# A change to a kernel

A Trainium2 kernel in Tile for eight cores. Each change is traced through the code before it is run; then its result is given, and at the end why.

## The inputs

From the reference program:

~~~python
D_MODEL = 2048
BATCH = 1
SEQ = 512
DEPTH = 1
GRID_W = 64
CTX_LEN = 256
MLA_HEADS = 8
MLA_NOPE = 128
MLA_ROPE = 64
MLA_QK_DIM = MLA_NOPE + MLA_ROPE
MLA_V = 128
MLA_Q_RANK = 512
MLA_KV_RANK = 256
NA_HEADS = 8
NA_HEAD_DIM = 128
NA_KH = 8
NA_KW = 16
MLA_OUT = MLA_HEADS * MLA_V
NA_WIDTH = NA_HEADS * NA_HEAD_DIM
MIX_WIDTH = MLA_OUT + NA_WIDTH
IN_MLA = MLA_Q_RANK + MLA_KV_RANK + MLA_ROPE
IN_WIDTH = IN_MLA + 3 * NA_WIDTH
N_EXPERTS = 16
EC_CAPACITY_FACTOR = 2
D_EXPERT = 1024
ROPE_THETA = 10000.0
EPS = 1e-6
Q_BLOCK = 128
N_MOD = 6
MLA_SCALE = MLA_QK_DIM ** -0.5
NA_SCALE = NA_HEAD_DIM ** -0.5
kernel_name = "hybrid_mla_natten_ec_moe_dit"
_drawn_inputs = setup_float32
def setup_float32(seed: int = 0) -> dict:
    key = jax.random.key(0)
    ks = jax.random.split(key, 32)
    f32 = jnp.float32
    D = D_MODEL
    def nrm(k, shape, scale):
        return jax.random.normal(k, shape, f32) * scale
    def gain(k, shape):
        return 1.0 + 0.02 * jax.random.normal(k, shape, f32)
    return {
        "x": nrm(ks[0], (BATCH, SEQ, D), 1.0),
        "c": nrm(ks[1], (BATCH, D), 1.0),
        "ctx": nrm(ks[2], (BATCH, CTX_LEN, D), 1.0),
        "c_ctx": nrm(ks[3], (D,), 1.0),
        "w_mod": nrm(ks[4], (DEPTH, D, N_MOD * D), 0.5 * D ** -0.5),
        "b_mod": nrm(ks[5], (DEPTH, N_MOD * D), 0.01),
        "g_norm1": gain(ks[6], (DEPTH, D)),
        "w_in": nrm(ks[7], (DEPTH, D, IN_WIDTH), D ** -0.5),
        "g_qa": gain(ks[8], (DEPTH, MLA_Q_RANK)),
        "w_qb": nrm(ks[9], (DEPTH, MLA_Q_RANK, MLA_HEADS * MLA_QK_DIM), MLA_Q_RANK ** -0.5),
        "g_kva": gain(ks[10], (DEPTH, MLA_KV_RANK)),
        "w_kvb": nrm(ks[11], (DEPTH, MLA_KV_RANK, MLA_HEADS * (MLA_NOPE + MLA_V)), MLA_KV_RANK ** -0.5),
        "g_q_mla": gain(ks[12], (DEPTH, MLA_QK_DIM)),
        "g_k_mla": gain(ks[13], (DEPTH, MLA_QK_DIM)),
        "g_q_na": gain(ks[14], (DEPTH, NA_HEAD_DIM)),
        "g_k_na": gain(ks[15], (DEPTH, NA_HEAD_DIM)),
        "rpb_na": nrm(ks[16], (DEPTH, NA_HEADS, 2 * NA_KH - 1, 2 * NA_KW - 1), 0.1),
        "g_out_mla": gain(ks[17], (DEPTH, MLA_OUT)),
        "g_out_na": gain(ks[18], (DEPTH, NA_WIDTH)),
        "w_out": nrm(ks[19], (DEPTH, MIX_WIDTH, D), MIX_WIDTH ** -0.5),
        "g_norm2": gain(ks[20], (DEPTH, D)),
        "w_router": nrm(ks[21], (DEPTH, D, N_EXPERTS), D ** -0.5),
        "w_gate": nrm(ks[22], (DEPTH, N_EXPERTS, D, D_EXPERT), D ** -0.5),
        "w_up": nrm(ks[23], (DEPTH, N_EXPERTS, D, D_EXPERT), D ** -0.5),
        "w_down": nrm(ks[24], (DEPTH, N_EXPERTS, D_EXPERT, D), D_EXPERT ** -0.5),
    }
def setup_float32(seed=0):
    import zlib
    import numpy as np
    out = dict(_drawn_inputs(seed))
    spreads = {}
    factors = {'b_mod': 3.359,
     'g_norm1': 8.0,
     'g_qa': 8.0,
     'g_kva': 8.0,
     'g_q_mla': 8.0,
     'g_k_mla': 8.0,
     'g_q_na': 8.0,
     'g_k_na': 8.0,
     'rpb_na': 8.0,
     'g_out_mla': 8.0,
     'g_out_na': 8.0,
     'g_norm2': 8.0}
    for name, (base, spread) in spreads.items():
        noise = np.random.default_rng([zlib.crc32(name.encode()), seed]).standard_normal(out[name].shape)
        drawn = base * np.exp(spread * noise) if base else spread * noise
        out[name] = __import__('jax').numpy.asarray(drawn.astype(out[name].dtype))
    for name, factor in factors.items():
        out[name] = (out[name] * factor).astype(out[name].dtype)
    return out
def setup_inputs():
    return {k: jnp.asarray(v).astype(jnp.bfloat16) for k, v in setup_float32(0).items()}
~~~

## The kernel

This version passes the check below.

~~~python
import numpy as np
import ml_dtypes
import concourse.bass as bass
from concourse import mybir
BF = mybir.dt.bfloat16
H = mybir.dt.float16
F32 = mybir.dt.float32
A = mybir.AluOpType
AF = mybir.ActivationFunctionType
AX = mybir.AxisListType.X
EPS = 1e-6
ALL = ("core_a", "core_b", "hbm")
GRP = [list(range(8))]
def input_shard_spec():
    return {
        "w_qb": (None, None, ALL),
        "w_kvb": (None, None, ALL),
        "rpb_na": (None, ALL, None, None),
        "g_out_mla": (None, ALL),
        "g_out_na": (None, ALL),
        "w_out": (None, None, ALL),
        "g_norm2": (None, ALL),
        "w_router": (None, ALL, None),
        "w_gate": (None, ALL, None, None),
        "w_up": (None, ALL, None, None),
        "w_down": (None, ALL, None, None),
    }
def _tables():
    p = np.arange(128)
    inv = 10000.0 ** (-np.arange(16, dtype=np.float64) / 16)
    f = p % 32
    r = np.arange(8)
    c = np.arange(64)
    isrow = (f < 16)[:, None]
    ar = np.where(isrow, r[None, :] * inv[f % 16][:, None], 0.0)
    ac = np.where(isrow, 0.0, c[None, :] * inv[f % 16][:, None])
    def ab(fn, sign):
        a = np.where(isrow, fn(ar) * sign, 0.0)
        b = np.where(isrow, 0.0, fn(ac) * sign)
        return np.concatenate([a, b], axis=1)
    one = np.ones((128, 1))
    quarter = (p // 32)[:, None]
    qs = np.where(quarter < 2, 1.0, np.where(quarter == 2, -1.0, 1.0))
    tq = np.where(quarter < 2, ab(np.cos, one), ab(np.sin, qs))
    tk1 = ab(np.cos, one)
    tk2 = ab(np.sin, np.where(quarter == 0, 1.0, -1.0))
    rope = np.concatenate([tq, tk1, tk2], axis=1).astype(np.float32)
    rq, cq = p // 16, p % 16
    mask = np.zeros((128, 10, 128), np.float32)
    col = 0
    for b in range(4):
        cqv = 16 * b + 15 - cq
        cs = np.clip(cqv - 8, 0, 48)
        for d in (-1, 0, 1):
            if not 0 <= b + d < 4:
                continue
            ck = 16 * (b + d) + p % 16
            ok = (ck[None, :] >= cs[:, None]) & (ck[None, :] < cs[:, None] + 16)
            mask[:, col, :] = np.where(ok, 0.0, -1e30)
            col += 1
    selm = np.zeros((8, 128, 2, 16), np.float32)
    selr = np.zeros((8, 16, 2, 128), np.float32)
    for k in range(8):
        for j in range(2):
            selm[k, :, j, 2 * k + j] = 1.0
            selr[k, 2 * k + j, j, :] = 1.0
    return rope, mask.reshape(128, 1280).astype(ml_dtypes.bfloat16), selm.reshape(8 * 128, 32), selr.reshape(8 * 16, 256)
class _Mem:
    SIZE = {BF: 2, H: 2, F32: 4}
    def __init__(self, pool, total):
        self.pool, self.holes, self.used = pool, [(0, total)], {}
    def alloc(self, shape, dt, name, top=False):
        n = self.SIZE[dt]
        for s in shape[1:]:
            n *= s
        n = (n + 63) // 64 * 64
        fits = [h for h in self.holes if h[1] - h[0] >= n]
        if not fits:
            raise MemoryError(f"{name} {n} {self.holes}")
        a, b = fits[-1] if top else fits[0]
        i = self.holes.index((a, b))
        off = b - n if top else a
        self.holes[i:i + 1] = [h for h in ((a, off), (off + n, b)) if h[1] > h[0]]
        t = self.pool.tile(shape, dt, name=name, offset=off)
        self.used[t.tensor.name] = (off, off + n)
        return t
    def fits(self, n, spare=0):
        return any(b - a >= n for a, b in self.holes) and sum(b - a for a, b in self.holes) >= n + spare
    def free(self, *tiles):
        for t in tiles:
            self.holes.append(self.used.pop(t.tensor.name))
        self.holes.sort()
        out = []
        for a, b in self.holes:
            if out and out[-1][1] == a:
                out[-1] = (out[-1][0], b)
            else:
                out.append((a, b))
        self.holes = out
def kernel(tc, ins, outs):
    nc = tc.nc
    out = outs[0]
    rope_d, mask_d, selm_d = [nc.inline_tensor(a, name=n) for a, n in zip(_tables(), ("ropec", "maskc", "selmc"))]
    pid = nc.sync.partition_id()
    x, ctx, w_in, w_mod = ins["x"], ins["ctx"], ins["w_in"], ins["w_mod"]
    sync_dep = mybir.DependencyInfo(mybir.DependencyClass.Sync, mybir.DependencyReason.DATA)
    with tc.sbuf_pool(name="all", bufs=1, reuse_waits="tile") as G, tc.tile_pool(name="dram", bufs=1, space=bass.MemoryType.DRAM) as DR, tc.psum_pool(name="ps", bufs=1) as PS:
        mem = _Mem(G, 206 * 1024)
        gt, free = mem.alloc, mem.free
        def b1(dt=F32, n=512):
            return PS.tile([128, n], dt, name="b1", tag="b1", bufs=2)
        def bl(dt=F32, n=512):
            return PS.tile([128, n], dt, name="bl", tag="bl", bufs=2)
        def b2(n=1024):
            return PS.tile([128, n], F32, name="b2", tag="b2", bufs=2)
        def after(ins_, dep):
            tc.add_manual_dep(ins_.ins, dep.ins.name, sync_dep, reason="order of the loads")
            return ins_
        line = []
        def queue(d):
            if len(line) >= 4:
                after(d, line[-4])
            line.append(d)
            return d
        every_mod = gt([128, 8, 8], F32, "every_mod")
        every_h = [gt([128, 8, 4, 96], H, f"every_h{q}") for q in range(4)]
        every_p = gt([128, 8, 768], H, "every_p")
        every_on = gt([128, 8, 260], F32, "every_on")
        every_om = gt([128, 8, 260], F32, "every_om")
        every_l = gt([128, 8, 84], F32, "every_l")
        every_r = gt([128, 8, 8], H, "every_r")
        xsT = gt([128, 8, 2, 128], H, "xsT")
        shared = [every_mod, *every_h, every_p, every_on, every_om, every_l, every_r, xsT]
        prmA = gt([128, 128], BF, "prmA")
        prmB = gt([128, 128], BF, "prmB")
        nc.vector.memset(prmA[:], 0.0)
        nc.vector.memset(prmB[:], 0.0)
        bm = ins["b_mod"]
        nc.scalar.dma_start(out=prmA[0:16, :], in_=ins["c"][0, :].rearrange("(a b) -> a b", b=128))
        nc.scalar.dma_start(out=prmA[16:32, :], in_=ins["c_ctx"][:].rearrange("(a b) -> a b", b=128))
        nc.scalar.dma_start(out=prmA[36:52, :], in_=ins["g_norm1"][0, :].rearrange("(a b) -> a b", b=128))
        wq_s = gt([128, 4, 192], BF, "wq_s")
        wkv_s = gt([128, 2, 256], BF, "wkv_s")
        ropec = gt([128, 216], F32, "ropec_s")
        maskt = gt([128, 1280], BF, "maskt")
        nc.scalar.dma_start(out=wq_s[:], in_=ins["w_qb"][0].rearrange("(k p) c -> p k c", p=128))
        nc.gpsimd.dma_start(out=maskt[:], in_=mask_d[:, :])
        nc.gpsimd.dma_start(out=wkv_s[:], in_=ins["w_kvb"][0].rearrange("(k p) c -> p k c", p=128))
        nc.gpsimd.dma_start(out=ropec[:], in_=rope_d[:, :])
        xt = gt([96, 2048], BF, "xt")
        wm = [gt([128, 16, 256], BF, f"wm{ch}") for ch in range(2)]
        for ch in range(2):
            nc.sync.dma_start(out=prmA[32 + 2 * ch:34 + 2 * ch, :], in_=bm[0, bass.ds(pid * 256 + 2048 * ch, 256)].rearrange("(a b) -> a b", b=128))
        nc.sync.dma_start(out=xt[0:64, :], in_=x[0, bass.ds(pid * 64, 64), :])
        nc.sync.dma_start(out=xt[64:96, :], in_=ctx[0, bass.ds(pid * 32, 32), :])
        def load_mod(ch, t, k0, k1):
            return nc.sync.dma_start(out=t[:, k0:k1, :], in_=w_mod[0, 128 * k0:128 * k1, bass.ds(pid * 256 + 2048 * ch, 256)].rearrange("(k p) c -> p k c", p=128))
        for k in (0, 8):
            for ch in range(2):
                load_mod(ch, wm[ch], k, k + 8)
        wi = gt([128, 16, 512], BF, "wi")
        def load_wi(i, k0=0, k1=16):
            off = (0, 832, 832 + 1024, 832 + 2048)[i]
            return nc.sync.dma_start(out=wi[:, k0:k1, 128 * i:128 * i + 128], in_=w_in[0, 128 * k0:128 * k1, bass.ds(pid * 128 + off, 128)].rearrange("(k p) c -> p k c", p=128))
        load_wi(0, 0, 8)
        nc.gpsimd.dma_start(out=prmB[16:20, :], in_=ins["g_qa"][0, :].rearrange("(a b) -> a b", b=128))
        nc.gpsimd.dma_start(out=prmB[20:22, :], in_=ins["g_kva"][0, :].rearrange("(a b) -> a b", b=128))
        for i, nm in ((0, "g_q_mla"), (1, "g_k_mla")):
            g = ins[nm]
            nc.gpsimd.dma_start(out=prmB[22 + i:23 + i, :], in_=g[:, 0:128])
            nc.gpsimd.dma_start(out=prmB[24 + i:25 + i, 0:64], in_=g[:, 128:192])
        for i, nm in enumerate(("g_q_na", "g_k_na")):
            nc.gpsimd.dma_start(out=prmB[26 + i:27 + i, :], in_=ins[nm][:, :])
        for i, nm in enumerate(("g_out_mla", "g_out_na")):
            nc.sync.dma_start(out=prmB[28 + i:29 + i, :], in_=ins[nm][:, :])
        padt = gt([15, 64], BF, "padt")
        nc.vector.memset(padt[:], 0.0)
        nc.sync.dma_start(out=padt[:, 16:47], in_=ins["rpb_na"][0, 0])
        padd = DR.tile([15, 64], BF, name="padd")
        nc.sync.dma_start(out=padd[:], in_=padt[:])
        idi = gt([128, 128], F32, "idi")
        idb = gt([128, 128], BF, "idb")
        flipb = gt([128, 128], BF, "flipb")
        idh = gt([128, 128], H, "idh")
        ddh = gt([128, 128], H, "ddh")
        ddt = gt([128, 2, 128], H, "ddt")
        idf = gt([128, 128], F32, "idf")
        ones_b = gt([128, 128], BF, "ones_b")
        cst = gt([128, 8], F32, "cst")
        iotaE = gt([128, 64, 16], H, "iotaE")
        thr = gt([128, 4, 512], BF, "thr")
        tid = gt([128, 512], F32, "tid")
        tdx = gt([128, 4, 128], F32, "tdx")
        tcol = gt([128, 4], F32, "tcol")
        nc.gpsimd.iota(idi[:], pattern=[[1, 128]], base=0, channel_multiplier=-1, allow_small_or_imprecise_dtypes=True)
        nc.vector.tensor_scalar(idb[:], idi[:], 0.0, None, A.is_equal)
        nc.vector.tensor_scalar(idh[:], idi[:], 0.0, None, A.is_equal)
        nc.vector.tensor_scalar(idf[:], idi[:], 0.0, None, A.is_equal)
        nc.vector.tensor_scalar(ddt[:, 0, :], idi[:], 64.0, None, A.is_equal)
        nc.vector.tensor_scalar(ddt[:, 1, :], idi[:], -64.0, None, A.is_equal)
        nc.vector.tensor_tensor(out=ddh[:], in0=ddt[:, 0, :], in1=ddt[:, 1, :], op=A.add)
        nc.vector.tensor_tensor(out=ddh[:], in0=ddh[:], in1=idh[:], op=A.add)
        nc.gpsimd.iota(idi[:], pattern=[[1, 128]], base=-127, channel_multiplier=1, allow_small_or_imprecise_dtypes=True)
        nc.vector.tensor_scalar(flipb[:], idi[:], 0.0, None, A.is_equal)
        nc.vector.memset(ones_b[:], 1.0)
        for i, v in enumerate((EPS, EPS * EPS, float(np.log(192.0 ** -0.5)), float(np.log(128.0 ** -0.5)), 0.0)):
            nc.vector.memset(cst[:, i:i + 1], v)
        eps_c, eps2_c, ls192, ls128, zero_c = (cst[:, i:i + 1] for i in range(5))
        nc.gpsimd.iota(tid[:].rearrange("p (b r c) -> p b r c", b=4, r=8), pattern=[[16, 4], [64, 8], [1, 16]], base=0, channel_multiplier=0, allow_small_or_imprecise_dtypes=True)
        nc.gpsimd.iota(iotaE[:], pattern=[[1, 64], [0, 16]], base=0, channel_multiplier=0, allow_small_or_imprecise_dtypes=True)
        for b in range(4):
            nc.vector.scalar_tensor_tensor(out=tdx[:, b], in0=tid[:, 128 * b:128 * b + 128], scalar=1.0, in1=idf[:], op0=A.mult, op1=A.mult, accum_out=tcol[:, b:b + 1])
            nc.vector.tensor_scalar(thr[:, b, :], tid[:], tcol[:, b:b + 1], -2e-38, A.is_lt, A.mult)
        free(tid, tdx, tcol)
        def rsq(o, i, scale, eps, lbias, tmp):
            nc.scalar.activation(tmp, i, AF.Ln, bias=eps, scale=scale)
            nc.scalar.activation(o, tmp, AF.Exp, bias=lbias, scale=-0.5)
        colA = gt([128, 128], F32, "colA")
        colB = gt([128, 128], F32, "colB")
        rows = gt([1, 6, 256], BF, "rows")
        selm = gt([128, 2, 16], F32, "selm")
        x_own = gt([128, 4, 256], BF, "x_own")
        wr = gt([128, 2, 16], BF, "wr")
        gate1 = gt([128, 256], F32, "gate1")
        sh2 = gt([128, 256], F32, "sh2")
        a2 = gt([128, 256], F32, "a2")
        gate2 = gt([128, 256], F32, "gate2")
        qa_c, kva_c = colB[:, 16:20], colB[:, 20:22]
        gqn, gkn, gqr, gkr, gqna, gkna, gom, gon = (colB[:, i:i + 1] for i in range(22, 30))
        experts = []
        pend = [("w_gate", j, c) if i == 0 else ("w_up", j, c) for j in range(2) for c in range(4) for i in range(2)]
        pend += [("w_down", j, c) for c in range(4) for j in range(2)]
        pend = [(*e, h_) for e in pend for h_ in range(4)]
        loaded = {}
        def prefetch(n, spare=0):
            print("PF", len(pend), sum(b - a for a, b in mem.holes))
            for _ in range(n):
                if not pend or not mem.fits(2048, spare):
                    return
                nm, j, c, h_ = pend.pop(0)
                if nm == "w_down":
                    t = gt([128, 2, 512], BF, f"e_{nm}{j}{c}{h_}", top=True)
                    src = ins[nm][0, j, 256 * h_:256 * h_ + 256, 512 * c:512 * c + 512]
                else:
                    t = gt([128, 4, 256], BF, f"e_{nm}{j}{c}{h_}", top=True)
                    src = ins[nm][0, j, 512 * h_:512 * h_ + 512, 256 * c:256 * c + 256]
                queue(nc.sync.dma_start(out=t[:], in_=src.rearrange("(k p) f -> p k f", p=128)))
                loaded.setdefault((nm, j, c), []).append(t)
        with tc.collective(replica_groups=GRP, shared_outs=[t[:] for t in shared], sems=len(shared)) as cc:
            sems = {t.tensor.name: s for t, s in zip(shared, cc.sems)}
            def bcast(dst, src, **kw):
                s = sems[dst.tensor.name]
                cc.remote_dma_broadcast_einops(dst[:], src, remote_sem=s, **kw)
                trig = cc.last_trigger
                cc.wait_inc(s, 16, acquire=[dst[:]])
                return trig
            sc = gt([128, 32], H, "sc")
            pt = b1(BF, 128)
            nc.tensor.transpose(pt[:, 0:32], prmA[0:32, :], idb[0:32, 0:32])
            sil = nc.scalar.activation(sc[:], pt[:, 0:32], AF.Silu)
            pre = nc.scalar.preload_act_table_set("natural_log_exp_and_others")
            after(pre, sil)
            scr = gt([96, 2048], BF, "scr")
            rst = gt([128, 4], F32, "rst")
            sqx = nc.scalar.activation(scr[:], xt[:], AF.Square, accum_out=rst[0:96, 0:1])
            after(sqx, pre)
            rsq(rst[0:96, 2:3], rst[0:96, 0:1], 1.0 / 2048, eps_c[0:96], zero_c[0:96], rst[0:96, 1:2])
            dg = gt([96, 96], H, "dg")
            nc.vector.tensor_scalar(dg[:], idh[0:96, 0:96], rst[0:96, 2:3], None, A.mult)
            pm = [b2(), b2()]
            mods = []
            for k0 in (0, 8):
                for ch in range(2):
                    for t in range(2):
                        mods.append(None)
                        for k in range(k0, k0 + 8):
                            mm = nc.tensor.matmul(pm[ch][:, 512 * t:512 * t + 2], wm[ch][:, k, 128 * t:128 * t + 128], sc[:, k::16], start=k == 0, stop=k == 15)
                        mods[-1] = mm
            pt = b1(BF, 128)
            nc.tensor.transpose(pt[:], prmA[:], idb[:])
            nc.vector.tensor_copy(colA[:], pt[:])
            modp = gt([128, 8], F32, "modp")
            for ch in range(2):
                nc.vector.tensor_tensor(out=modp[:, 4 * ch:4 * ch + 4].rearrange("p (t l) -> p t l", l=2), in0=pm[ch][:].rearrange("p (t l) -> p t l", t=2)[:, :, 0:2], in1=colA[:, 32 + 2 * ch:34 + 2 * ch].unsqueeze(2).to_broadcast([128, 2, 2]), op=A.add)
            t_mod = bcast(every_mod, modp[:], repeat="R p f -> S p R f")
            after(load_wi(0, 8, 16), mods[-1])
            free(*wm)
            a1 = gt([128, 16, 2], F32, "a1")
            sh1 = gt([128, 16, 2], F32, "sh1")
            ev = every_mod[:].rearrange("p r (c t l) -> p r c t l", c=2, t=2)
            for l in range(2):
                nc.vector.tensor_copy(sh1[:, :, l].rearrange("p (r t) -> p r t", t=2), ev[:, :, 0, :, l])
                nc.vector.scalar_tensor_tensor(out=a1[:, :, l].rearrange("p (r t) -> p r t", t=2), in0=ev[:, :, 1, :, l], scalar=1.0, in1=colA[:, 36:52].rearrange("p (r t) -> p r t", t=2), op0=A.add, op1=A.mult)
            hx = gt([128, 16, 96], H, "hx")
            hf = gt([128, 16, 96], F32, "hf")
            t_h = []
            for q in range(4):
                tl = b1(F32, 384)
                for k in range(4):
                    kk = 4 * q + k
                    nc.tensor.matmul(tl[:, 96 * k:96 * k + 96], xt[:, 128 * kk:128 * kk + 128], dg[:], start=True, stop=True)
                tv = tl[:].rearrange("p (k t) -> p k t", k=4)
                ks = slice(4 * q, 4 * q + 4)
                for l, (u, v) in enumerate(((0, 64), (64, 96))):
                    nc.vector.tensor_tensor(out=hf[:, ks, u:v], in0=tv[:, :, u:v], in1=a1[:, ks, l:l + 1].to_broadcast([128, 4, v - u]), op=A.mult)
                    nc.vector.tensor_tensor(out=hx[:, ks, u:v], in0=hf[:, ks, u:v], in1=sh1[:, ks, l:l + 1].to_broadcast([128, 4, v - u]), op=A.add)
                t_h.append(bcast(every_h[q], hx[:, ks, :], repeat="R p k f -> S p R k f"))
            free(xt, scr, hf, dg, hx, prmA, idi, ddt)
            after(load_wi(2), t_h[2])
            pt = b1(BF, 128)
            nc.tensor.transpose(pt[:], prmB[:], idb[:])
            nc.vector.tensor_copy(colB[:], pt[:])
            nc.vector.tensor_copy(colB[64:96, 24:26], colB[32:64, 24:26])
            nc.vector.tensor_copy(colB[96:128, 24:26], colB[0:32, 24:26])
            free(prmB)
            def hl(k):
                return every_h[k // 4][:, :, k % 4, 0:64].rearrange("p r (b c) -> p b r c", c=16)
            def hc(k):
                return every_h[k // 4][:, :, k % 4, 64:96]
            bias3 = gt([128, 8, 48], BF, "bias3")
            pa = padd[:]
            for r in range(8):
                src = bass.AP(tensor=pa.tensor, offset=pa.offset + r * 64, ap=[[1, 16], [64, 8], [1, 48]])
                nc.sync.dma_start(out=bias3[16 * r:16 * r + 16, :, :], in_=src)
            pp, pk, pq = b2(768), b2(768), bl()
            def proj(dst, w0, k, with_ctx):
                mm = nc.tensor.matmul(dst[:, 0:512].rearrange("p (b r c) -> p b r c", b=4, r=8), wi[:, k, w0:w0 + 128], hl(k), start=k == 0, stop=k == 15)
                if with_ctx:
                    mm2 = nc.tensor.matmul(dst[:, 512:768].rearrange("p (r c) -> p r c", r=8), wi[:, k, w0:w0 + 128], hc(k), start=k == 0, stop=k == 15)
                    return mm, mm2
            for q in range(4):
                for k in range(4 * q, 4 * q + 4):
                    lastp = proj(pp, 0, k, True)[1]
            p_own = gt([128, 768], H, "p_own")
            p_cp = nc.vector.tensor_copy(p_own[:, 0:512], pp[:, 0:512])
            nc.scalar.copy(p_own[:, 512:768], pp[:, 512:768])
            t_p = bcast(every_p, p_own[:], repeat="R p f -> S p R f")
            with tc.issue_after(p_cp.ins):
                wq = gt([128, 4, 256], H, "wq")
                wkv = gt([128, 2, 256], H, "wkv")
                for k in range(4):
                    g = qa_c[:, k:k + 1]
                    nc.vector.tensor_scalar(wq[:, k, 0:192], wq_s[:, k, :], g, None, A.mult)
                    nc.vector.tensor_scalar(wq[:, k, 192:224], wq_s[:, k, 160:192], g, None, A.mult)
                    nc.vector.tensor_scalar(wq[:, k, 224:256], wq_s[:, k, 128:160], g, None, A.mult)
                for k in range(2):
                    nc.vector.tensor_scalar(wkv[:, k, :], wkv_s[:, k, :], kva_c[:, k:k + 1], None, A.mult)
                tq = gt([128, 512], F32, "tq")
                tk1 = gt([128, 512], F32, "tk1")
                tk2 = gt([128, 512], F32, "tk2")
                for i, (t, gcol) in enumerate(((tq, gqr), (tk1, gkr), (tk2, gkr))):
                    o = 72 * i
                    t4 = t[:].rearrange("p (b r c) -> p b r c", b=4, r=8)
                    for b in range(4):
                        nc.vector.tensor_tensor(out=t4[:, b], in0=ropec[:, o:o + 8].unsqueeze(2).to_broadcast([128, 8, 16]), in1=ropec[:, o + 8 + 16 * b:o + 24 + 16 * b].unsqueeze(1).to_broadcast([128, 8, 16]), op=A.add)
                    nc.vector.tensor_scalar(t[:], t[:], gcol, None, A.mult)
                gqk = gt([128, 1], F32, "gqk")
                nc.vector.tensor_tensor(out=gqk[:], in0=gqn, in1=gkn, op=A.mult)
                nab = gt([128, 1280], BF, "nab")
                col = 0
                for b in range(4):
                    d0, d1 = (0 if b else 1), (3 if b < 3 else 2)
                    n = (d1 - d0) * 128
                    nc.vector.tensor_tensor(out=nab[:, col:col + n].rearrange("p (d r c) -> p d r c", r=8, c=16), in0=maskt[:, col:col + n].rearrange("p (d r c) -> p d r c", r=8, c=16), in1=bias3[:].rearrange("p r (d c) -> p d r c", c=16)[:, d0:d1], op=A.add)
                    col += n
                free(wq_s, wkv_s, maskt, bias3, padt)
            def later_mod(chs):
                for ch in chs:
                    wm.append(gt([128, 16, 256], BF, f"wm{ch}"))
                    for k in (0, 8):
                        queue(after(load_mod(ch, wm[ch], k, k + 8), t_p))
            queue(after(load_wi(1), t_p))
            queue(after(load_wi(3), t_p))
            later_mod((2, 3))
            wo = gt([128, 16, 256], BF, "wo")
            wos = ins["w_out"][0].rearrange("(k p) c -> p k c", p=128)
            for k in (8, 0):
                queue(after(nc.sync.dma_start(out=wo[:, k:k + 8, :], in_=wos[:, k:k + 8, :]), t_p))
            for ch in range(2, 6):
                nc.sync.dma_start(out=rows[:, ch - 2, :], in_=bm[0:1, bass.ds(pid * 256 + 2048 * ch, 256)])
            nc.sync.dma_start(out=rows[:, 4, :], in_=ins["g_norm2"][:, :])
            nc.sync.dma_start(out=selm[:], in_=selm_d[bass.ds(pid * 128, 128), :].rearrange("p (j e) -> p j e", j=2))
            nc.sync.dma_start(out=wr[:], in_=ins["w_router"][0].rearrange("(m p) e -> p m e", p=128))
            for r in range(8):
                nc.sync.dma_start(out=x_own[16 * r:16 * r + 16, :, :], in_=x[0, 64 * r:64 * r + 64, bass.ds(pid * 256, 256)].rearrange("(b c) d -> c b d", b=4))
            for k in range(16):
                for mm_ in proj(pk, 256, k, True):
                    if k == 0:
                        after(mm_, lastp)
            kn_f = gt([128, 768], F32, "kn_f")
            sq = gt([128, 2, 768], BF, "sq")
            nc.vector.tensor_copy(kn_f[:], pk[:])
            nc.scalar.activation(sq[:, 1, :], kn_f[:], AF.Square)
            halves = ((0, 512), (512, 768))
            lnt = gt([128, 768], F32, "lnt")
            evp = every_p
            kpe = evp[0:64, 6, :]
            skv = gt([128, 2, 768], BF, "skv")
            sqp = gt([128, 4, 512], BF, "sqp")
            spe = gt([64, 768], BF, "spe")
            lnq = gt([128, 512], F32, "lnq")
            nc.vector.tensor_tensor(out=skv[:], in0=evp[:, 4:6, :], in1=evp[:, 4:6, :], op=A.mult)
            nc.vector.tensor_tensor(out=sqp[:], in0=evp[:, 0:4, 0:512], in1=evp[:, 0:4, 0:512], op=A.mult)
            nc.scalar.activation(spe[:], kpe, AF.Square)
            kk = gt([128, 768], H, "kk")
            nc.gpsimd.tensor_tensor(out=kk[0:64, 0:512], in0=kpe[:, 0:512], in1=tk1[0:64, :], op=A.mult)
            nc.gpsimd.tensor_tensor(out=kk[64:96, 0:512], in0=evp[32:64, 6, 0:512], in1=tk2[32:64, :], op=A.mult)
            nc.gpsimd.tensor_tensor(out=kk[96:128, 0:512], in0=evp[0:32, 6, 0:512], in1=tk2[0:32, :], op=A.mult)
            nc.gpsimd.tensor_scalar(kk[0:64, 512:768], kpe[:, 512:768], gkr[0:64], None, A.mult)
            nc.gpsimd.memset(kk[64:128, 512:768], 0.0)
            zq = b2(1024)
            for i in range(2):
                for k in range(4):
                    nc.tensor.matmul(zq[:, 512 * i:512 * i + 512], wq[:, k, 128 * i:128 * i + 128], evp[:, k, 0:512], start=k == 0, stop=k == 3)
            pmk = [b1(), b1(F32, 256)]
            for h_, (u, v) in zip(pmk, halves):
                for k in range(2):
                    nc.tensor.matmul(h_[:], ones_b[:], skv[:, k, u:v], start=k == 0, stop=k == 1)
            zk = b2(768)
            for (u, v) in halves:
                for k in range(2):
                    nc.tensor.matmul(zk[:, u:v], wkv[:, k, 0:128], evp[:, 4 + k, u:v], start=k == 0, stop=k == 1)
            rkv = gt([128, 768], F32, "rkv")
            for h_, (u, v) in zip(pmk, halves):
                nc.scalar.activation(lnt[:, u:v], h_[:], AF.Ln, bias=eps_c, scale=1.0 / 256)
            nc.scalar.activation(rkv[:], lnt[:], AF.Exp, scale=-0.5)
            szq = gt([128, 2, 512], BF, "szq")
            nc.scalar.activation(szq[:, 0, :], zq[:, 0:512], AF.Square)
            nc.scalar.activation(szq[0:64, 1, :], zq[0:64, 512:1024], AF.Square)
            zku = gt([128, 768], F32, "zku")
            nc.vector.tensor_tensor(out=zku[:], in0=zk[:], in1=rkv[:], op=A.mult)
            sz = gt([128, 768], BF, "sz")
            nc.scalar.activation(sz[:], zku[:], AF.Square)
            ps1 = b2(768)
            for (u, v) in halves:
                nc.tensor.matmul(ps1[:, u:v], ones_b[0:64, :], spe[:, u:v], start=True, stop=False)
                nc.tensor.matmul(ps1[:, u:v], ones_b[:], sz[:, u:v], start=False, stop=True)
            qz = gt([128, 2, 512], F32, "qz")
            nc.vector.tensor_tensor(out=qz[:, 1, :], in0=zq[:, 512:1024], in1=tq[:], op=A.mult)
            nc.vector.tensor_scalar(qz[:, 0, :], zq[:, 0:512], gqk[:], None, A.mult)
            sq_ps = bl()
            nc.tensor.matmul(sq_ps[:], ones_b[:], szq[:, 0, :], start=True, stop=False)
            nc.tensor.matmul(sq_ps[:], ones_b[0:64, :], szq[0:64, 1, :], start=False, stop=True)
            scq = bl()
            for k in range(4):
                nc.tensor.matmul(scq[:], ones_b[:], sqp[:, k, :], start=k == 0, stop=k == 3)
            scq_s = gt([128, 512], F32, "scq_s")
            nc.scalar.activation(scq_s[:], scq[:], AF.Copy, scale=EPS * 192.0 / 512.0)
            nc.vector.tensor_tensor(out=scq_s[:], in0=scq_s[:], in1=sq_ps[:], op=A.add)
            rqm = gt([128, 512], F32, "rqm")
            rsq(rqm[:], scq_s[:], 1.0 / 192, eps2_c, ls192, lnq[:])
            rk_m = gt([128, 768], F32, "rk_m")
            rsq(rk_m[:], ps1[:], 1.0 / 192, eps_c, zero_c, lnt[:])
            qm = gt([128, 2, 512], H, "qm")
            km = gt([128, 2, 768], H, "km")
            kr = b2(768)
            for (u, v) in halves:
                nc.tensor.matmul(kr[:, u:v], ddh[:], kk[:, u:v], start=True, stop=True)
            nc.gpsimd.tensor_tensor(out=qm[:, 1, :], in0=qz[:, 1, :], in1=rqm[:], op=A.mult)
            nc.vector.tensor_tensor(out=qm[:, 0, :], in0=qz[:, 0, :], in1=rqm[:], op=A.mult)
            nc.vector.tensor_tensor(out=km[:, 0, :], in0=zku[:], in1=rk_m[:], op=A.mult)
            nc.vector.tensor_tensor(out=km[:, 1, :], in0=kr[:], in1=rk_m[:], op=A.mult)
            rvp = b1(F32, 8)
            for t in range(6):
                for k in range(2):
                    nc.tensor.matmul(rvp[:, t:t + 1], skv[:, k, 128 * t:128 * t + 128], ones_b[:, 0:1], start=k == 0, stop=k == 1)
            rv = gt([128, 2, 8], F32, "rv")
            rsq(rv[:, 1, 0:6], rvp[:, 0:6], 1.0 / 256, eps_c, zero_c, rv[:, 0, 0:6])
            pvm = b2(768)
            for t in range(6):
                for k in range(2):
                    nc.tensor.matmul(pvm[:, 128 * t:128 * t + 128], evp[:, 4 + k, 128 * t:128 * t + 128], wkv[:, k, 128:256], start=k == 0, stop=k == 1)
            vm = gt([128, 6, 128], H, "vm")
            nc.vector.tensor_tensor(out=vm[:], in0=pvm[:].rearrange("p (t d) -> p t d", t=6), in1=rv[:, 1, 0:6].unsqueeze(2).to_broadcast([128, 6, 128]), op=A.mult)
            for k in range(16):
                proj(pq, 128, k, False)
            vn = gt([128, 6, 128], H, "vn")
            qn_f = gt([128, 512], F32, "qn_f")
            nc.scalar.copy(qn_f[:], pq[:])
            nc.scalar.activation(sq[:, 0, 0:512], qn_f[:], AF.Square)
            qnT = gt([128, 512], H, "qnT")
            knT = gt([128, 768], H, "knT")
            rq = gt([128, 512], F32, "rq")
            rk = gt([128, 768], F32, "rk")
            ssq = b1()
            nc.tensor.matmul(ssq[:], ones_b[:], sq[:, 0, 0:512], start=True, stop=True)
            ssk = b2(768)
            for (u, v) in halves:
                nc.tensor.matmul(ssk[:, u:v], ones_b[:], sq[:, 1, u:v], start=True, stop=True)
            rsq(rq[:], ssq[:], 1.0 / 128, eps_c, ls128, lnt[:, 0:512])
            rsq(rk[:], ssk[:], 1.0 / 128, eps_c, zero_c, lnt[:])
            nc.vector.scalar_tensor_tensor(out=qnT[:], in0=qn_f[:], scalar=gqna, in1=rq[:], op0=A.mult, op1=A.mult)
            nc.vector.scalar_tensor_tensor(out=knT[:], in0=kn_f[:], scalar=gkna, in1=rk[:], op0=A.mult, op1=A.mult)
            scb = gt([128, 16, 64], H, "scb")
            nc.gpsimd.tensor_copy(scb[:], sc[:, 0:16].unsqueeze(2).to_broadcast([128, 16, 64]))
            def mod_late(pair, dsts):
                pb = bl(F32, 256)
                for h_, i in enumerate(pair):
                    nc.tensor.matmul(pb[64 * h_:64 * h_ + 64, :], ones_b[0:1, 0:64], rows[:, i, :], start=True, stop=False, skip_group_check=True)
                for k in range(16):
                    for h_, i in enumerate(pair):
                        nc.tensor.matmul(pb[64 * h_:64 * h_ + 64, :], scb[:, k, :], wm[2 + i][:, k, :], start=False, stop=k == 15, skip_group_check=True)
                for h_, (i, dst) in enumerate(zip(pair, dsts)):
                    src = pb[64 * h_:64 * h_ + 64, :]
                    if i == 2:
                        for o in range(2):
                            nc.vector.scalar_tensor_tensor(out=dst[64 * o:64 * o + 64, :], in0=src, scalar=1.0, in1=g2b[64 * h_:64 * h_ + 64, :], op0=A.add, op1=A.mult)
                    else:
                        nc.vector.tensor_copy(dst[0:64, :], src)
                        nc.scalar.copy(dst[64:128, :], src)
            g2b = gt([128, 256], F32, "g2b")
            pg = b1(F32, 256)
            nc.tensor.matmul(pg[:], ones_b[0:1, :], rows[:, 4, :], start=True, stop=True)
            nc.vector.tensor_copy(g2b[:], pg[:])
            free(every_p, sqp, skv, spe, rkv, zku, rk_m, sz, kk, tk1, tk2, tq, wq, wkv, szq, scq_s, rqm, qz, lnq, rv)
            later_mod((4, 5))
            prefetch(120, 22000)
            st = gt([128, 8, 3], F32, "st")
            Pb = [gt([128, 768], H, f"P{i}") for i in range(3)]
            Pt = [gt([128, 768], H, f"Pt{i}") for i in range(3)]
            sob = gt([128, 512], BF, "so")
            turn = [0]
            def soft(i, S, P, n):
                nm, sm, ri = st[:, i, 0:1], st[:, i, 1:2], st[:, i, 2:3]
                nc.vector.tensor_reduce(out=nm, in_=S, axis=AX, op=A.max, negate=True)
                nc.scalar.activation(P[:, 0:n], S, AF.Exp, bias=nm, accum_out=sm)
                nc.vector.reciprocal(out=ri, in_=sm)
                nc.vector.tensor_scalar(P[:, 0:n], P[:, 0:n], ri, None, A.mult)
            def finish(oT, gcol, dstt, every):
                nc.scalar.activation(sob[:], oT[:], AF.Square)
                nc.vector.tensor_scalar(dstt[:, 0:256].bitcast(H), oT[:], gcol, None, A.mult)
                sp = b1(F32, 4)
                for b in range(4):
                    nc.tensor.matmul(sp[:, b:b + 1], sob[:, 128 * b:128 * b + 128], ones_b[:, 0:1], start=True, stop=True)
                nc.vector.tensor_copy(dstt[:, 256:260], sp[:])
                return bcast(every, dstt[:], repeat="R p f -> S p R f")
            def attend(i, S, l0, vals, oT, b):
                n = 768 - l0
                w = turn[0] % 3
                turn[0] += 1
                P, pts = Pb[w], Pt[w]
                soft(i, S[:, l0:768], P, n)
                nb = n // 128
                tp = b1(H, 1024)
                for j in range(nb):
                    nc.tensor.transpose(tp[:, 128 * j:128 * j + 128], P[:, 128 * j:128 * j + 128], idh[:])
                (nc.vector.tensor_copy if i % 2 else nc.scalar.copy)(pts[:, 0:n], tp[:, 0:n])
                for j in range(nb):
                    nc.tensor.matmul(oT[:, 128 * b:128 * b + 128], vals[j], pts[:, 128 * j:128 * j + 128], start=j == 0, stop=j == nb - 1)
            on_s = gt([128, 260], F32, "on_s")
            om_s = gt([128, 260], F32, "om_s")
            col = 0
            sh2h = gt([128, 256], H, "sh2h")
            s2T = gt([128, 2, 128], H, "s2T")
            vnT = gt([128, 768], H, "vnT")
            def vproj(u, v, f, pv, k0, k1):
                for k in range(k0, k1):
                    o = pv[:, 0:v - u].rearrange("p (b r c) -> p b r c", b=4, r=8) if u == 0 else pv[:, 0:v - u].rearrange("p (r c) -> p r c", r=8)
                    nc.tensor.matmul(o, wi[:, k, 384:512], f(k), start=k == 0, stop=k == 15)
                if k1 == 16:
                    nc.scalar.copy(vnT[:, u:v], pv[:, 0:v - u])
            def mscore(b):
                S = b2(768)
                for (u, v) in halves:
                    for i in range(2):
                        nc.tensor.matmul(S[:, u:v], qm[:, i, 128 * b:128 * b + 128], km[:, i, u:v], start=i == 0, stop=i == 1)
                return S
            vmt = [vm[:, j, :] for j in range(6)]
            Ss = [mscore(0), mscore(1)]
            mod_late((0, 1), (gate1, sh2))
            for k in range(16):
                nc.gpsimd.tensor_tensor(out=wo[:, k, :].bitcast(H), in0=wo[:, k, :], in1=gate1[:], op=A.mult)
            pv = bl()
            omT = bl()
            free(*wm[2:4])
            prefetch(120, 22000)
            vproj(0, 512, hl, pv, 0, 8)
            attend(4, Ss[0], 0, vmt, omT, 0)
            Ss.append(mscore(2))
            vproj(0, 512, hl, pv, 8, 16)
            attend(5, Ss[1], 0, vmt, omT, 1)
            Ss.append(mscore(3))
            pv1 = bl()
            vproj(512, 768, hc, pv1, 0, 16)
            attend(6, Ss[2], 0, vmt, omT, 2)
            nc.vector.tensor_copy(sh2h[:], sh2[:])
            tp2 = b1(H, 1024)
            for m in range(2):
                nc.tensor.transpose(tp2[:, 128 * m:128 * m + 128], sh2h[:, 128 * m:128 * m + 128], idh[:])
            nc.vector.tensor_copy(s2T[:].rearrange("p m t -> p (m t)"), tp2[:, 0:256])
            tpv = b1(H, 1024)
            for t in range(6):
                nc.tensor.transpose(tpv[:, 128 * t:128 * t + 128], vnT[:, 128 * t:128 * t + 128], idh[:])
            nc.vector.tensor_copy(vn[:].rearrange("p t d -> p (t d)"), tpv[:, 0:768])
            attend(7, Ss[3], 0, vmt, omT, 3)
            t_om = finish(omT, gom, om_s, every_om)
            free(vnT, wi, *every_h)
            prefetch(120, 24000)
            onT = bl()
            for b in range(4):
                k0, k1 = max(b - 1, 0), min(b + 2, 4)
                n = (k1 - k0) * 128
                S = b2(768)
                l0 = 512 - n
                nc.tensor.matmul(S[:, l0:512], qnT[:, 128 * b:128 * b + 128], knT[:, 128 * k0:128 * k1], start=True, stop=False)
                nc.tensor.matmul(S[:, l0:512], flipb[:], nab[:, col:col + n], start=False, stop=True)
                nc.tensor.matmul(S[:, 512:768], qnT[:, 128 * b:128 * b + 128], knT[:, 512:768], start=True, stop=True)
                col += n
                if b == 2:
                    mod_late((2, 3), (a2, gate2))
                attend(b, S, l0, [vn[:, kk_, :] for kk_ in list(range(k0, k1)) + [4, 5]], onT, b)
            t_on = finish(onT, gon, on_s, every_on)
            wr2 = gt([128, 2, 16], H, "wr2")
            a2c = gt([128, 2], F32, "a2c")
            pa2 = b1(F32, 256)
            for m in range(2):
                nc.tensor.matmul(pa2[:, 128 * m:128 * m + 128], a2[:, 128 * m:128 * m + 128], idf[:], start=True, stop=True)
                nc.vector.tensor_copy(a2c[:, m:m + 1], pa2[:, 128 * m:128 * m + 1])
                nc.vector.tensor_scalar(wr2[:, m, :], wr[:, m, :], a2c[:, m:m + 1], None, A.mult)
            free(*wm[4:], g2b, scb, qnT, knT, vn, vm, qm, km, qn_f, kn_f, sq, rq, rk, lnt, nab, st, sob, *Pb, *Pt)
            prefetch(120, 34000)
            x1 = gt([128, 4, 256], H, "x1")
            z = gt([128, 4, 256], F32, "z")
            aff = gt([128, 4, 16], F32, "aff")
            rank16 = gt([128, 4, 16], H, "rank16")
            rs = gt([128, 3, 4], F32, "rs")
            rsl = gt([128, 2, 4], F32, "rsl")
            rab = gt([128, 2, 4], F32, "rab")
            lg = gt([128, 84], F32, "lg")
            zT = gt([128, 2, 512], H, "zT")
            tmp = gt([128, 4, 256], F32, "tmp")
            x1q = gt([128, 4, 256], BF, "x1q")
            def inv(i, e):
                nc.vector.reduce_sum(out=rs[:, i, :], in_=e[:, :, 256:260].rearrange("p r b -> p b r"), axis=AX)
                rsq(rab[:, i, :], rs[:, i, :], 1.0 / 1024, eps_c, zero_c, rsl[:, i, :])
            def merge(i, e):
                res = []
                for b in range(4):
                    if b % 2 == 0:
                        p_ = (b1, bl)[i]()
                    o = p_[:, 256 * (b % 2):256 * (b % 2) + 256]
                    for k in range(8):
                        nc.tensor.matmul(o, e[:, k, 64 * b:64 * b + 64].bitcast(H), wo[:, 8 * i + k, :].bitcast(H), start=k == 0, stop=k == 7)
                    res.append(o)
                return res
            inv(0, every_om)
            for b, pa in enumerate(merge(0, every_om)):
                nc.vector.scalar_tensor_tensor(out=tmp[:, b, :], in0=pa, scalar=rab[:, 0, b:b + 1], in1=x_own[:, b, :], op0=A.mult, op1=A.add)
            inv(1, every_on)
            for b, pa in enumerate(merge(1, every_on)):
                nc.vector.scalar_tensor_tensor(out=x1[:, b, :], in0=pa, scalar=rab[:, 1, b:b + 1], in1=tmp[:, b, :], op0=A.mult, op1=A.add)
                nc.scalar.activation(x1q[:, b, :], x1[:, b, :], AF.Square, accum_out=lg[:, 64 + b:65 + b])
                tpz = b2()[:, 0:512].bitcast(H)
                for m in range(2):
                    nc.tensor.transpose(tpz[:, 128 * m:128 * m + 128], x1[:, b, 128 * m:128 * m + 128], idh[:])
                nc.scalar.copy(zT[:, :, 128 * b:128 * b + 128], tpz[:, 0:256].rearrange("p (m t) -> p m t", m=2))
            pl = b1(F32, 128)
            for b in range(4):
                for m in range(2):
                    nc.tensor.matmul(pl[:, 16 * b:16 * b + 16], zT[:, m, 128 * b:128 * b + 128], wr2[:, m, :], start=m == 0, stop=m == 1)
            for m in range(2):
                nc.tensor.matmul(pl[:, 64:80], s2T[:, m, :], wr[:, m, :], start=m == 0, stop=m == 1)
            nc.vector.tensor_copy(lg[:, 0:64], pl[:, 0:64])
            nc.vector.tensor_copy(lg[:, 68:84], pl[:, 64:80])
            for b in range(4):
                nc.gpsimd.tensor_tensor(out=z[:, b, :], in0=x1[:, b, :], in1=a2[:], op=A.mult)
            t_l = bcast(every_l, lg[:], repeat="R p f -> S p R f")
            free(wo, every_on, every_om, on_s, om_s, tmp, zT, s2T, sh2h, x1q)
            Pm = gt([128, 4, 64, 16], H, "Pm")
            h2 = gt([128, 4, 256], H, "h2")
            h2f = z
            xo = gt([128, 2, 1024], H, "xo")
            tot = gt([128, 84], F32, "tot")
            r2 = gt([128, 4], F32, "r2")
            lo = gt([128, 4, 16], F32, "lo")
            mx = gt([128, 3, 4], F32, "mx")
            own = gt([128, 2, 4], F32, "own")
            ownt = gt([128, 2, 4, 16], F32, "ownt")
            rnk = gt([128, 4, 2], F32, "rnk")
            rnh = gt([128, 8], H, "rnh")
            junk = gt([128, 512], BF, "junk")
            Po = gt([128, 4, 2, 64], F32, "Po")
            gsl = gt([128, 1], F32, "gsl")
            prefetch(120, 0)
            nc.vector.reduce_sum(out=tot[:], in_=every_l[:].rearrange("p r f -> p f r"), axis=AX)
            rsq(r2[:], tot[:, 64:68], 1.0 / 2048, eps_c, zero_c, rs[:, 2, :])
            for b in range(4):
                nc.vector.scalar_tensor_tensor(out=lo[:, b, :], in0=tot[:, 16 * b:16 * b + 16], scalar=r2[:, b:b + 1], in1=tot[:, 68:84], op0=A.mult, op1=A.add)
            nc.vector.tensor_reduce(out=mx[:, 0, :], in_=lo[:], axis=AX, op=A.max)
            nc.vector.tensor_tensor(out=lo[:], in0=lo[:], in1=mx[:, 0, :].unsqueeze(2).to_broadcast([128, 4, 16]), op=A.subtract)
            nc.scalar.activation(lo[:], lo[:], AF.Exp)
            nc.vector.reduce_sum(out=mx[:, 1, :], in_=lo[:], axis=AX)
            nc.vector.reciprocal(out=mx[:, 2, :], in_=mx[:, 1, :])
            nc.vector.tensor_tensor(out=aff[:], in0=lo[:], in1=mx[:, 2, :].unsqueeze(2).to_broadcast([128, 4, 16]), op=A.mult)
            for j in range(2):
                nc.vector.tensor_tensor(out=ownt[:, j], in0=aff[:], in1=selm[:, j, :].unsqueeze(1).to_broadcast([128, 4, 16]), op=A.mult)
            nc.vector.reduce_sum(out=own[:], in_=ownt[:], axis=AX)
            for j in range(2):
                bc = b1()
                for b in range(4):
                    nc.tensor.matmul(bc[:, 128 * b:128 * b + 128], own[:, j, b:b + 1].to_broadcast([128, 128]), idf[:], start=True, stop=True)
                for b in range(4):
                    nc.vector.scalar_tensor_tensor(out=junk[:], in0=bc[:], scalar=own[:, j, b:b + 1], in1=thr[:, b, :], op0=A.subtract, op1=A.is_gt, accum_out=rnk[:, b, j:j + 1])
            nc.vector.tensor_copy(rnh[:], rnk[:].rearrange("p b j -> p (b j)"))
            t_r = bcast(every_r, rnh[:], repeat="R p f -> S p R f")
            nc.vector.tensor_copy(rank16[:].rearrange("p b (r j) -> p b r j", j=2), every_r[:].rearrange("p r (b j) -> p b r j", b=4))
            for b in range(4):
                nc.gpsimd.tensor_scalar(h2f[:, b, :], z[:, b, :], r2[:, b:b + 1], None, A.mult)
                nc.gpsimd.tensor_tensor(out=h2[:, b, :], in0=h2f[:, b, :], in1=sh2[:], op=A.add)
            for b in range(4):
                nc.vector.tensor_tensor(out=Pm[:, b], in0=iotaE[:], in1=rank16[:, b, :].unsqueeze(1).to_broadcast([128, 64, 16]), op=A.is_equal)
            for m in range(2):
                for n in range(2):
                    px = (b1, bl)[n]()
                    for b in range(4):
                        nc.tensor.matmul(px[:], h2[:, b, 128 * m:128 * m + 128], Pm[:, b].rearrange("p s e -> p (s e)")[:, 512 * n:512 * n + 512], start=b == 0, stop=b == 3)
                    (nc.scalar.copy if n else nc.vector.tensor_copy)(xo[:, m, :].rearrange("p (e s) -> p s e", e=16)[:, 32 * n:32 * n + 32, :], px[:].rearrange("p (s e) -> p s e", e=16))
            t_x = bcast(xsT, xo[:], rearrange="R p m (S f) -> S p R m f")
            for b in range(4):
                nc.vector.tensor_tensor(out=Po[:, b], in0=iotaE[:, :, 0].unsqueeze(1).to_broadcast([128, 2, 64]), in1=rnk[:, b, :].unsqueeze(2).to_broadcast([128, 2, 64]), op=A.is_equal)
            pgs = b1(F32, 2)
            for b in range(4):
                nc.tensor.matmul(pgs[:], Po[:, b].rearrange("p j s -> p (j s)"), own[:, :, b], start=b == 0, stop=b == 3)
            for j in range(2):
                nc.vector.tensor_copy(gsl[64 * j:64 * j + 64, :], pgs[64 * j:64 * j + 64, j:j + 1])
            free(tot, lo, mx, own, ownt, rnk, junk, h2, wr2, a2c, xo, Po, thr, z, sh2, a2, gate1, x_own, selm, wr, rows, every_l, iotaE, flipb, ddh)
        Gm = gt([128, 8, 512], H, "Gm")
        y_all = gt([128, 8, 256], BF, "y_all")
        act = gt([128, 2, 8, 64], BF, "act")
        ysb = gt([128, 2048], BF, "ysb")
        fin = gt([128, 4, 256], BF, "fin")
        sgs = [gt([128, 2, 64], F32, f"sg{i}") for i in range(2)]
        prefetch(120)
        xk = xsT[:].rearrange("p r m f -> p (r m) f")
        for r in range(8):
            pg = (b1, bl)[r % 2](H, 1024)
            for b in range(4):
                for j in range(2):
                    nc.tensor.transpose(pg[64 * j:64 * j + 64, 128 * b:128 * b + 128], Pm[:, b, :, 2 * r + j], idh[:])
            (nc.scalar.copy if r % 2 else nc.vector.tensor_copy)(Gm[:, r, :], pg[:, 0:512])
        free(Pm)
        prefetch(120)
        for j in range(2):
            for c in range(4):
                ps = (b1, bl)[c % 2](F32, 256)
                pv4 = ps[:].rearrange("p (i t s) -> p i t s", i=2, t=2)
                for i, nm in enumerate(("w_gate", "w_up")):
                    w = loaded[nm, j, c]
                    for t in range(2):
                        for k in range(16):
                            nc.tensor.matmul(pv4[:, i, t, :], w[k // 4][:, k % 4, 128 * t:128 * t + 128], xk[:, k, 64 * j:64 * j + 64], start=k == 0, stop=k == 15)
                sg = sgs[c % 2]
                nc.scalar.activation(sg[:], pv4[:, 0], AF.Silu)
                nc.vector.tensor_tensor(out=act[:, j, 2 * c:2 * c + 2, :], in0=sg[:], in1=pv4[:, 1], op=A.mult)
                free(*loaded["w_gate", j, c], *loaded["w_up", j, c])
                prefetch(120, 18000)
        allf = [gt([128, 8, 256], BF, f"allf{b}") for b in range(4)]
        prefetch(120)
        with tc.collective(replica_groups=GRP, shared_outs=[t[:] for t in (y_all, *allf)], sems=5) as cc:
            py = [b2(), b2()]
            for c in range(4):
                o = py[c // 2][:, 512 * (c % 2):512 * (c % 2) + 512]
                for k in range(8):
                    for j in range(2):
                        nc.tensor.matmul(o[64 * j:64 * j + 64, :], act[:, j, k, :], loaded["w_down", j, c][k // 2][:, k % 2, :], start=k == 0, stop=k == 7, skip_group_check=True)
                nc.vector.tensor_scalar(ysb[:, 512 * c:512 * c + 512], o, gsl[:], None, A.mult)
            cc.remote_dma_broadcast_einops(y_all[:], ysb[:], remote_sem=cc.sems[0], rearrange="R p (S f) -> S p R f")
            cc.wait_inc(cc.sems[0], 16, acquire=[y_all[:]])
            for b in range(4):
                po = (b1, bl)[b % 2](F32, 256)
                for r in range(8):
                    nc.tensor.matmul(po[:], Gm[:, r, 128 * b:128 * b + 128], y_all[:, r, :], start=r == 0, stop=r == 7)
                nc.vector.tensor_tensor(out=po[:], in0=po[:], in1=gate2[:], op=A.mult)
                nc.vector.tensor_tensor(out=fin[:, b, :], in0=po[:], in1=x1[:, b, :], op=A.add)
                cc.remote_dma_broadcast_einops(allf[b][:], fin[:, b, :], remote_sem=cc.sems[1 + b], repeat="R p f -> S p R f")
                cc.wait_inc(cc.sems[1 + b], 16, acquire=[allf[b][:]])
            for b in range(4):
                (nc.sync if b % 2 else nc.scalar).dma_start(out=out[0].rearrange("(r b c) d -> b r c d", r=8, b=4)[b], in_=allf[b][:].rearrange("p s f -> p (s f)"))
~~~

## The check

Each version is built for the chip and then run in the instruction-level simulator with its race detector on. The run must end, and the outputs must be finite and agree with the reference within bounds. A version can fail by a data race, a semaphore race, a deadlock, NaN or inf, wrong values, a read of memory that it has not written, or a refusal by the build. The simulator fills memory that was never written with NaN and refuses most reads of bytes that still belong to an earlier tile. Tile gives a tile its slot at its first write; tiles of one tag take their slots in the order in which the code first writes them, while other ready work may be reordered; a deadlock over slots is found when the kernel is built.

## Change 1, to the kernel above

~~~diff
--- before.py
+++ after.py
@@ -2,6 +2,7 @@
 import ml_dtypes
 import concourse.bass as bass
 from concourse import mybir
+from concourse.replica_groups import get_cc_xor_peer_info
 BF = mybir.dt.bfloat16
 H = mybir.dt.float16
 F32 = mybir.dt.float32
@@ -772,7 +773,14 @@
                     nc.tensor.matmul(po[:], Gm[:, r, 128 * b:128 * b + 128], y_all[:, r, :], start=r == 0, stop=r == 7)
                 nc.vector.tensor_tensor(out=po[:], in0=po[:], in1=gate2[:], op=A.mult)
                 nc.vector.tensor_tensor(out=fin[:, b, :], in0=po[:], in1=x1[:, b, :], op=A.add)
-                cc.remote_dma_broadcast_einops(allf[b][:], fin[:, b, :], remote_sem=cc.sems[1 + b], repeat="R p f -> S p R f")
-                cc.wait_inc(cc.sems[1 + b], 16, acquire=[allf[b][:]])
+            for arm in tc.SwitchCoreId([mybir.EngineType.Pool], n=512):
+                rank = arm.logical % 8
+                peer = get_cc_xor_peer_info(arm.logical, rank, node_id_4=arm.node_id_4)
+                for b in range(4):
+                    cc.remote_dma(allf[b][:, rank, :], fin[:, b, :], remote_sem=cc.sems[1 + b], pid=peer.peer_pid, routing_id=peer.peer_routing_id, dma_engine_mask=peer.peer_dma_mask)
+                if rank == 0:
+                    for b in range(4):
+                        n_ = sum(bin(get_cc_xor_peer_info(arm.logical + r, r, node_id_4=arm.node_id_4).peer_dma_mask).count("1") for r in range(8))
+                        cc.wait_inc(cc.sems[1 + b], n_, acquire=[allf[b][:]])
             for b in range(4):
                 (nc.sync if b % 2 else nc.scalar).dma_start(out=out[0].rearrange("(r b c) d -> b r c d", r=8, b=4)[b], in_=allf[b][:].rearrange("p s f -> p (s f)"))
~~~

### Trace

1. The diff in order.
 - The import adds `get_cc_xor_peer_info`. No memory is involved.
 - Inside `for b in range(4)` the broadcast of `fin[:, b, :]` into `allf[b]` and its `cc.wait_inc(cc.sems[1 + b], 16, acquire=[allf[b][:]])` are removed.
 - A `tc.SwitchCoreId([mybir.EngineType.Pool], n=512)` block is added. Each arm issues four `cc.remote_dma` writes into `allf[b][:, rank, :]` on one peer. Only the arm with `rank == 0` issues four `cc.wait_inc`.
 - The four output DMAs that read `allf[b]` are unchanged.
 - No tile, PSUM tag or allocation changes.

2. Shapes. `fin[:, b, :]` is [128, 256] bf16. `allf[b]` is [128, 8, 256], so `allf[b][:, rank, :]` is [128, 256]. Rank 0 covers elements 0..255 of the row, rank 3 covers 768..1023 and rank 7 covers 1792..2047. Is any slot hit twice or left out? Eight senders with distinct ranks fill eight slots, so the slots of one receiver are disjoint and complete. Both sides lie in SBUF, which a DMA may reach.

3. Which core receives? The arguments are `(arm.logical, rank)` and the name says xor. Logical 0 has rank 0, and 0 xor 0 = 0. Logical 3 gives 3 xor 3 = 0, and logical 7 gives 7 xor 7 = 0. In the next group, logical 11 has rank 3, and 11 xor 3 = 8. Every sender therefore addresses rank 0 of its group. Each issues four writes, and none addresses ranks 1 to 7. The broadcast, by contrast, filled `allf` on every core.

4. Semaphores on the receiver. `cc.sems[1 + b]` is a separate semaphore for each b, so two blocks cannot fill one another's count. In the rank-0 arm, `n_` sums the set mask bits for senders `arm.logical + r`, r = 0..7, each toward the same core. For r = 7 the arguments equal those the sender itself uses. If each engine in a mask posts one increment, `n_` is the full sum, and the old constant 16 is consistent with two engines for each of eight senders. The lines of `remote_dma` are not printed, so the per-engine increment rests on this agreement. The Trainium skill's DMA page says only the full count means all data landed; `n_` is that full count on rank 0.

5. Does moving the send after the loop break `fin`? `fin[:, b, :]` is written on VectorE for all b before the switch, and Tile tracks that read. The four slices are separate, so a later b does not overwrite an earlier source. This place closes on the `fin[:, b, :]` indices.

6. The removed waits. Formerly every core ran `cc.wait_inc(..., 16, acquire=[allf[b][:]])` before reading. Now ranks 1 to 7 have no acquire. Can their output DMAs still be reached? The line `(nc.sync if b % 2 else nc.scalar).dma_start(out=..., in_=allf[b][:]...)` stands outside the switch and has no rank test, so all eight cores execute it four times.

7. Who writes `allf[b]` on rank 3 before that read? Its own arm writes to rank 0's memory. The other seven arms also write to rank 0. No local instruction writes `allf`. Its allocation is `gt([128, 8, 256], BF, f"allf{b}")`, made after expert weights were freed; it is 4096 bytes per partition. Those bytes were never written under that name on rank 3: they hold freed tiles' data or NaN fill. Rank 0 reads all eight slots after its waits and is sound.

8. Could ranks 1 to 7 be excused? The printed lines give `out` no sharding, and each core stores the complete result. Whether the comparison takes only one core's output is not shown. The read itself nevertheless happens on every core, and such a DMA read of unwritten or earlier-tile bytes is itself a failure.

9. Other places. The switch names only Pool, and sends from Pool are likely admissible. The 512 arms enlarge only the Pool stream; whether the builder minds is not printed.

10. Weighing. Rank 0's gather is consistent in slots and counts. The certain fault is on ranks 1 to 7: four output DMAs read `allf` with no writer on that core. The likely forecast is a refused read of stale or unwritten bytes; NaN or wrong outputs from those cores come second. The remaining doubt is whether those cores' reads and outputs are examined.

Verdict before the run: it reads memory that it has not written, or goes out of bounds (chance of passing: 27 in 100).

### Result

The version read memory that it had not written, or went out of bounds.

~~~text
concourse.bass_interp.WorkerFailure: Worker process crashed during simulation: 2 (exit code 1), 3 (exit code 1), 4 (exit code 1), 5 (exit code 1), 6 (exit code 1), 7 (exit code 1), 8 (exit code 1)
Worker 2 raised RuntimeError: Attempt to read data for sbuf tensor allf0_2068 (id: 246) accessed memory that's potentially conflicting with
- every_h3_108 (line 85, id: 10)
- e_w_gate100_949 (line 85, id: 148)
- e_w_gate101_951 (line 85, 
~~~

## Why change 1 failed

Another version passed the same check. Against the failing version:

~~~diff
--- before.py
+++ after.py
@@ -757,6 +757,8 @@
                 prefetch(120, 18000)
         allf = [gt([128, 8, 256], BF, f"allf{b}") for b in range(4)]
         prefetch(120)
+        for t in allf:
+            nc.gpsimd.memset(t[:], 0.0)
         with tc.collective(replica_groups=GRP, shared_outs=[t[:] for t in (y_all, *allf)], sems=5) as cc:
             py = [b2(), b2()]
             for c in range(4):
~~~

Every arm sends to `peer.peer_pid`. By the name and the passing run, the peer is likely logical xor rank, which is rank 0 for all eight cores, so the four `cc.remote_dma` writes into `allf[b][:, rank, :]` land on rank 0 alone. The output loop has no rank test: all eight cores still read `allf[b]`.

On ranks 1 to 7 nothing writes `allf` under that name. First-fit `gt` placed it on holes left by `free(vnT, wi, *every_h)` and by the freed `w_gate` tiles. Among the earlier owners that the message, cut off in print, names for `allf0_2068` are `every_h3_108`, `e_w_gate100_949` and `e_w_gate101_951`. Workers 2 to 8 fail and worker 1 is absent, matching the seven cores that receive no data (worker 1 as rank 0 is likely).

The deciding rule, from the check and the message: most reads of bytes that still belong to an earlier tile are refused, these output DMAs' reads among them. The removed broadcasts gave every core its own `allf`.

The repair's `nc.gpsimd.memset(t[:], 0.0)` makes `allf` the owner everywhere. It silences the check: ranks 1 to 7 now write zeros to `out`, yet the run passes, so their output is likely not compared. The refusal of the failing version is the simulator's; what a chip would store there is not shown, and whether anyone uses that `out` is not printed.

The trace in hindsight. The forecast was right. Step 7 decided it, with step 3's receivers. Step 6 errs in "Now ranks 1 to 7 have no acquire": the output DMAs stand after the join, which pads the other arms to rank 0's count, so they do have a wait, but one that no data stands behind. Recounted: 8 × 256 × 2 = 4096 bytes, and the slots 0..255 and 1792..2047 hold. The result settles step 10's doubt whether these reads are examined, and, of step 7's choice, it shows earlier tiles' bytes for `allf0`. The repaired version's pass supports step 4's `n_` and step 9's switch in the simulator. Step 4 rested on unprinted lines of `remote_dma`, step 3 on the helper's name.

To carry over. When a broadcast to all cores becomes sends to one core, check every later read of the destination that all cores still execute, and ask who writes those bytes on each core that receives nothing.
